# A change to a kernel

A Trainium2 kernel in Tile. Each change is traced through the code before it is run; then its result is given, and at the end why.

## The inputs

From the reference program:

~~~python
D_MODEL = 1024
BATCH = 1
SEQ = 1024
DEPTH = 2
N_A = max(1, DEPTH // 2)
N_B = DEPTH - N_A
HGRN_HEADS = 8
HGRN_DK = D_MODEL // HGRN_HEADS
HGRN_DV = D_MODEL // HGRN_HEADS
HGRN_FDIM = HGRN_HEADS * HGRN_DK
HGRN_CHUNK = 16
SB_HEADS = 8
SB_HEAD_DIM = 128
SB_DIM = SB_HEADS * SB_HEAD_DIM
SB_QBLOCK = 128
PEER_HEADS = 4
PEER_NKEYS = 128
PEER_N = PEER_NKEYS * PEER_NKEYS
PEER_DK = 256
PEER_TOPK = 16
PEER_TOKEN_BLOCK = 128
NORM_EPS = 1e-6
kernel_name = 'hgrn2_stickbreak_peer_yoco'
_drawn_inputs = setup_inputs
def setup_inputs(seed: int = 0) -> dict:
    key = jax.random.key(seed)
    ks = jax.random.split(key, 22)
    D = D_MODEL
    def nrm(k, shape, std):
        return jax.random.normal(k, shape, jnp.float32) * std
    return {
        'x': nrm(ks[0], (BATCH, SEQ, D), 1.0),
        'c': nrm(ks[1], (BATCH, D), 1.0),
        'ada_w': nrm(ks[2], (DEPTH, D, 6 * D), 0.5 * D ** -0.5),
        'ada_b': nrm(ks[3], (DEPTH, 6 * D), 0.02),
        'norm_mix_g': 1.0 + nrm(ks[4], (DEPTH, D), 0.02),
        'norm_ffn_g': 1.0 + nrm(ks[5], (DEPTH, D), 0.02),
        'hgrn_w_in': nrm(ks[6], (N_A, D, 2 * HGRN_FDIM + 2 * D), D ** -0.5),
        'hgrn_lb_logits': nrm(ks[7], (N_A + 1, HGRN_FDIM), 0.5),
        'hgrn_onorm_g': 1.0 + nrm(ks[8], (N_A, D), 0.02),
        'hgrn_w_out': nrm(ks[9], (N_A, D, D), D ** -0.5),
        'kv_ada_w': nrm(ks[10], (D, 2 * D), 0.5 * D ** -0.5),
        'kv_ada_b': nrm(ks[11], (2 * D,), 0.02),
        'kv_norm_g': 1.0 + nrm(ks[12], (D,), 0.02),
        'kv_w': nrm(ks[13], (D, 2 * SB_DIM), D ** -0.5),
        'sb_w_q': nrm(ks[14], (N_B, D, SB_DIM), D ** -0.5),
        'sb_w_out': nrm(ks[15], (N_B, SB_DIM, D), SB_DIM ** -0.5),
        'peer_w_q': nrm(ks[16], (DEPTH, D, PEER_HEADS * PEER_DK), D ** -0.5),
        'peer_subkeys': nrm(ks[17], (DEPTH, PEER_HEADS, 2, PEER_NKEYS, PEER_DK // 2), (PEER_DK // 2) ** -0.5),
        'peer_u': nrm(ks[18], (DEPTH, PEER_N, D), D ** -0.5),
        'peer_v': nrm(ks[19], (DEPTH, PEER_N, D), PEER_HEADS ** -0.5),
        'final_norm_g': 1.0 + nrm(ks[20], (D,), 0.02),
    }
def setup_inputs(seed=0):
    import zlib
    import numpy as np
    out = dict(_drawn_inputs(seed))
    spreads = {}
    factors = {'norm_mix_g': 6.387,
     'norm_ffn_g': 37.152,
     'hgrn_lb_logits': 3.934,
     'hgrn_onorm_g': 8.0,
     'kv_ada_b': 6.29,
     'kv_norm_g': 28.028,
     'final_norm_g': 8.099}
    for name, (base, spread) in spreads.items():
        noise = np.random.default_rng([zlib.crc32(name.encode()), seed]).standard_normal(out[name].shape)
        drawn = base * np.exp(spread * noise) if base else spread * noise
        out[name] = __import__('jax').numpy.asarray(drawn.astype(out[name].dtype))
    for name, factor in factors.items():
        out[name] = (out[name] * factor).astype(out[name].dtype)
    return out
~~~

## The kernel

This version passes the check below.

~~~python
import math
from contextlib import ExitStack, nullcontext
import numpy as np
import concourse.bass as bass
import concourse.tile as tile
from concourse import mybir
from concourse.masks import make_identity
from concourse._compat import with_exitstack
F32 = mybir.dt.float32
BF16 = mybir.dt.bfloat16
I32 = mybir.dt.int32
U32 = mybir.dt.uint32
AF = mybir.ActivationFunctionType
ALU = mybir.AluOpType
PSUM = bass.MemoryType.PSUM
DRAM = bass.MemoryType.DRAM
EPS = 1e-6
G0 = [[0, 1], [2, 3, 4], [5, 6, 7]]
G1 = [[0, 1, 2, 3], [4, 5, 6, 7]]
GH, GMAX = 3, 4
TAIL = 2
PRE = 0
FREE = 1
LEAD, RLEAD = 100, 60
NC = 2
NEG = -3.0e38
T0, PERIOD = 305.0, 207.0
W0 = [(5, 230), (250, T0 + 2 * PERIOD - 25), (T0 + 1.8 * PERIOD, T0 + 5 * PERIOD - 60)]
W1 = [(T0 + 4.7 * PERIOD, T0 + 8.2 * PERIOD), (T0 + 7.9 * PERIOD, T0 + 11.8 * PERIOD)]
@with_exitstack
def tile_model(ctx, tc, x, cin, small, ada, w_in, w_out, kvada, kvw, sbq, sbo, wq, subk, tab0, tab1, out):
    nc = tc.nc
    V, S, G, T = nc.vector, nc.scalar, nc.gpsimd, nc.tensor
    cp = ctx.enter_context(tc.tile_pool(name="cp", bufs=1))
    sp = ctx.enter_context(tc.tile_pool(name="sp", bufs=1))
    bp = ctx.enter_context(tc.tile_pool(name="bp", bufs=1))
    pp = ctx.enter_context(tc.tile_pool(name="pp", bufs=1, space=PSUM))
    dp = ctx.enter_context(tc.tile_pool(name="dp", bufs=1, space=DRAM))
    BUFS = dict(wt=4, h=8, T=2, K=2, g=7, hn2=1, hq=2, gs=1, st=1)
    PBUFS = dict(ps=2, pj=2, po=1, pq=1, va=2)
    seq = [0]
    def unit(tag, shape=(128, 1024)):
        seq[0] += 1
        return bp.tile(list(shape), F32, tag=tag, name=f"{tag}_{seq[0]}", bufs=BUFS[tag])
    spare_half = []
    def half_tile():
        if not spare_half:
            t = unit("g", (128, 2048))
            spare_half.extend([t[:, 0:1024], t[:, 1024:2048]])
        return spare_half.pop(0)
    def ktile():
        return unit("K", (128, 4096))
    def group_tile(n=GMAX):
        t = unit("T", (128, 1024 * GMAX))
        spare = [t[:, 1024 * i:1024 * i + 1024] for i in range(n, GMAX)]
        return t[:, 0:1024 * n].rearrange("p (k t) -> p k t", k=8), spare
    def parts(t):
        return [t[:, 1024 * i:1024 * i + 1024] for i in range(4)]
    def at(t):
        tc.cur_priority = int(20 * t) + 10
    def sm(tag, shape, dt=F32, bufs=2):
        seq[0] += 1
        return sp.tile(list(shape), dt, tag=tag, name=f"{tag}_{seq[0]}", bufs=bufs)
    def bank(tag="ps"):
        seq[0] += 1
        return pp.tile([128, 512], F32, tag=tag, name=f"{tag}_{seq[0]}", bufs=PBUFS[tag])
    last = {}
    def after(key):
        return tc.issue_after(last[key]) if key in last else nullcontext()
    def load(dst, ap):
        last["load"] = nc.sync.dma_start(out=dst, in_=ap).ins
    def hold(ap, places):
        if not places:
            return wload(ap)
        t = places.pop(0)
        load(t, ap)
        return t.rearrange("p (k n) -> p k n", k=8)
    def wload(ap, tag="wt", shape=(128, 8, 128)):
        t = unit(tag, shape)
        load(t if len(shape) == 2 else t.rearrange("p k n -> p (k n)"), ap)
        return t
    crow, trow = unit("wt", (128, 1024))[0:1, :], unit("wt", (128, 1024))[0:1, :]
    nc.sync.dma_start(out=crow, in_=cin)
    sml = cp.tile([128, small.shape[1]], F32, name="sml")
    nc.sync.dma_start(out=sml, in_=small)
    adab = sml[:, 8:104]
    nmg, nfg = sml[:, 104:120], sml[:, 120:136]
    kvg, kvb = sml[:, 136:144], sml[:, 144:160]
    fin = sml[:, 184:192]
    ong, lbl = sml[:, 160:168], sml[:, 168:184]
    ident = cp.tile([128, 128], F32, name="ident")
    make_identity(nc, ident)
    anti = cp.tile([128, 128], F32, name="anti")
    G.memset(anti, 0.0)
    G.affine_select(out=anti, in_=anti, compare_op=ALU.not_equal, fill=1.0, base=-127, pattern=[[1, 128]], channel_multiplier=1)
    ones = cp.tile([128, 128], F32, name="ones")
    G.memset(ones, 1.0)
    nhalf = cp.tile([128, GH, 8], F32, name="nhalf")
    G.memset(nhalf, -0.5)
    iota16 = cp.tile([128, 16], F32, name="iota16")
    G.iota(iota16, pattern=[[1, 16]], base=0, channel_multiplier=0, allow_small_or_imprecise_dtypes=True)
    amask = cp.tile([128, 128], I32, name="amask")
    neg = cp.tile([128, 1], F32, name="neg")
    G.memset(neg, -1.0)
    start = cp.tile([128, GH * 8, 16], BF16, name="start")
    G.memset(start, 0.0)
    G.memset(start[:, :, 0:1], 1.0)
    delta = cp.tile([128, 32], F32, name="delta")
    G.memset(delta, 0.0)
    for i in range(4):
        G.affine_select(out=delta, in_=delta, compare_op=ALU.not_equal, fill=1.0, base=-32 * i, pattern=[[-1, 32]], channel_multiplier=1)
    def zero_where(t, pattern, base, cm, op):
        G.affine_select(out=t, in_=t, compare_op=op, fill=0.0, base=base, pattern=pattern, channel_multiplier=cm)
    mk = []
    for lvl in range(3):
        m = sm("qr", [128, 128 * GMAX], bufs=1)[:, 0:128]
        G.memset(m, 1.0)
        if lvl == 0:
            zero_where(m, [[1, 128]], 0, -1, ALU.is_ge)
            v3 = m.rearrange("p (c j) -> p c j", j=16)
            zero_where(v3, [[-16, 8], [0, 16]], 0, 1, ALU.is_ge)
        else:
            B = 16 << (lvl - 1)
            v3 = m.rearrange("p (c two j) -> p c two j", two=2, j=B)
            G.memset(v3[:, :, 0, :], 0.0)
            z = v3[:, :, 1, :]
            n = 128 // (2 * B)
            zero_where(z, [[-2 * B, n], [0, B]], 0, 1, ALU.is_ge)
            zero_where(z, [[2 * B, n], [0, B]], B - 1, -1, ALU.is_ge)
        mi = cp.tile([128, 128], I32, name=f"mk{lvl}")
        V.tensor_copy(mi, m)
        mk.append(mi)
    m = sm("qr", [128, 128 * GMAX], bufs=1)[:, 0:128]
    G.memset(m, 0.0)
    G.affine_select(out=m, in_=m, compare_op=ALU.is_gt, fill=1.0, base=-127, pattern=[[1, 128]], channel_multiplier=1)
    V.tensor_copy(amask, m)
    NSC = 2
    scTs = []
    for i in range(NSC):
        t = cp.tile([128, 128], F32, name=f"scT{i}")
        G.memset(t, 0.0)
        scTs.append(t)
    hts = [unit("h") for _ in range(8)]
    def row_bcast(col, k0, n, tag):
        ps = bank(tag)
        for k in range(n):
            T.transpose(ps[:, 128 * k:128 * k + 128], col[:, k0 + k:k0 + k + 1].to_broadcast([128, 128]), ident)
        return ps
    S.activation(trow, crow, AF.Tanh, scale=0.5)
    V.scalar_tensor_tensor(crow, trow, 1.0, crow, op0=ALU.add, op1=ALU.mult)
    act_c = unit("hn2")
    for half in range(2):
        c = slice(512 * half, 512 * half + 512)
        ps = bank()
        T.matmul(ps, lhsT=ones[0:1, :], rhs=crow[:, c], start=True, stop=True)
        S.activation(act_c[:, c], ps, AF.Copy, scale=0.5)
    lb = cp.tile([128, 8], F32, name="lb")
    fb = cp.tile([128, 8], F32, name="fb")
    fa = cp.tile([128, 8], F32, name="fa")
    onh = cp.tile([128, 8], F32, name="onh")
    V.tensor_sub(lb, lbl[:, 0:8], lbl[:, 8:16])
    S.activation(lb, lb, AF.Sigmoid)
    V.tensor_scalar(out=fb, in0=lb, scalar1=-0.5, scalar2=0.5, op0=ALU.mult, op1=ALU.add)
    V.tensor_scalar(out=fa, in0=lb, scalar1=0.5, scalar2=0.5, op0=ALU.mult, op1=ALU.add)
    V.tensor_scalar_mul(onh, ong, 0.5)
    modc = [cp.tile([128, 48], F32, name=f"modc{l}") for l in range(2)]
    modk = cp.tile([128, 16], F32, name="modk")
    def mod_cols(dst, src_ap, n, bias, tags):
        acc = sm("macc", [128, 16])
        for g in range(n):
            w = tags[g % len(tags)]
            w = half_tile() if isinstance(w, str) else w
            load(w, src_ap[g])
            V.scalar_tensor_tensor(w, w, 1.0, act_c, op0=ALU.mult, op1=ALU.mult, accum_out=acc[:, g:g + 1])
        V.tensor_add(dst[:, 0:n], acc[:, 0:n], bias)
    LATE = ["half"]
    def mod(l, m, tags):
        mod_cols(modc[l][:, 8 * m:8 * m + 8], ada[l, 8 * m:8 * m + 8], 8, adab[:, 48 * l + 8 * m:48 * l + 8 * m + 8], tags)
    def fold_gain(scale, gain):
        V.scalar_tensor_tensor(scale, scale, 1.0, gain, op0=ALU.add, op1=ALU.mult)
    def mods_mix(l, tags):
        mod(l, 0, tags[:8])
        mod(l, 1, tags[-8:])
        fold_gain(modc[l][:, 8:16], nmg[:, 8 * l:8 * l + 8])
    def mods_ffn(l):
        mod(l, 2, LATE)
        mod(l, 3, LATE)
        mod(l, 4, LATE)
        fold_gain(modc[l][:, 32:40], nfg[:, 8 * l:8 * l + 8])
    def mods_out(l):
        mod(l, 5, LATE)
    def rstd_of(src, scratch, tag):
        n = len(scratch)
        ss = sm(f"ss_{tag}", [128, 2])
        for i, t in enumerate(scratch):
            S.activation(t, src[:, 1024 // n * i:1024 // n * (i + 1)], AF.Square, accum_out=ss[:, i:i + 1])
        r = sm(f"rstd_{tag}", [128, 1])
        if n == 2:
            G.tensor_tensor(out=ss[:, 0:1], in0=ss[:, 0:1], in1=ss[:, 1:2], op=ALU.add)
        G.tensor_scalar(out=r, in0=ss[:, 0:1], scalar1=1.0 / 1024, scalar2=EPS, op0=ALU.mult, op1=ALU.add)
        G.tensor_tensor(out=r, in0=r, in1=nhalf[:, 0, 0:1], op=ALU.pow)
        return r
    def normed(h, dst):
        r = rstd_of(h, [dst], "mix")
        S.activation(dst, h, AF.Copy, scale=r)
        return dst
    def normed_blocks(blocks):
        return [normed(hts[b], t) for b, t in zip(blocks, parts(ktile()))]
    def norm_T(hs, dst, scale, shift, rev=False):
        for half in range(2):
            ps = bank()
            for j in range(4):
                k = 4 * half + j
                if rev:
                    T.matmul(ps[:, 128 * j:128 * j + 128], lhsT=hs[:, 128 * k:128 * k + 128], rhs=anti, start=True, stop=True)
                else:
                    T.transpose(ps[:, 128 * j:128 * j + 128], hs[:, 128 * k:128 * k + 128], ident)
            for j in range(4):
                k = 4 * half + j
                src = ps[:, 128 * j:128 * j + 128]
                if j % 2:
                    last["norm"] = S.activation(dst[:, k, :], src, AF.Identity, scale=scale[:, k:k + 1], bias=shift[:, k:k + 1]).ins
                else:
                    V.tensor_scalar(out=dst[:, k, :], in0=src, scalar1=scale[:, k:k + 1], scalar2=shift[:, k:k + 1], op0=ALU.mult, op1=ALU.add)
    def blk(i):
        return slice(128 * i, 128 * i + 128)
    def mix_row(l, half):
        g = unit("gs", (128, 512))
        S.copy(g, row_bcast(modc[l], 16 + 4 * half, 4, "ps"))
        return g
    def mix_out(oT, blocks, w_ap, l, t0, t1):
        n = len(blocks)
        at(t0)
        for half in range(2):
            at(t0 + (t1 - t0) * half / 2)
            gsb = mix_row(l, half)
            ws = [wload(w_ap[4 * half + c]) for c in range(4)]
            for i, b in enumerate(blocks):
                at(t0 + (t1 - t0) * (half * n + i) / (2 * n))
                ps = bank()
                for c in range(4):
                    for k in range(8):
                        T.matmul(ps[:, blk(c)], lhsT=oT[:, k, blk(i)], rhs=ws[c][:, k, :], start=(k == 0), stop=(k == 7))
                V.tensor_tensor(out=ps, in0=gsb, in1=ps, op=ALU.mult)
                hh = hts[b][:, 512 * half:512 * half + 512]
                V.tensor_tensor(out=hh, in0=hh, in1=ps, op=ALU.add)
    state = unit("st", (128, 8, 128))
    G.memset(state, 0.0)
    R = {}
    sc_i = [0]
    def hgrn_group(blocks, t0, t1):
        at(t0)
        d = t1 - t0
        n = len(blocks)
        hT, _ = group_tile(n)
        for b in blocks:
            if b in G0[0]:
                load(hts[b], x[blk(b), :])
            else:
                with tc.issue_after(last["w_in"]):
                    load(hts[b], x[blk(b), :])
        with after("norm0"):
            hss = normed_blocks(blocks)
        for i, hs in enumerate(hss):
            norm_T(hs, hT[:, :, blk(i)], modc[0][:, 8:16], modc[0][:, 0:8])
        oT, spare = group_tile(n)
        last["w_in"] = last["load"]
        r8 = sm("r8", [128, GH, 8])
        for hd in range(8):
            at(t0 + 0.67 * d * hd / 8)
            hgrn_head(n, hd, hT, oT, r8, [])
            if hd == 3:
                gsb = [mix_row(0, 0)]
            if hd % 4 == 3:
                norm_heads(n, hd // 4, oT, r8)
        last["w_in"] = last["load"]
        mix_route(oT, blocks, gsb, spare, t0 + 0.67 * d, t1)
    def mix_route(oT, blocks, gsb, spare, t0, t1):
        n = len(blocks)
        d = t1 - t0
        when = [t0 + d * (0.2 + 0.8 * i / n) for i in range(n)]
        at(t0)
        hT, spare2 = group_tile(n)
        held = spare + spare2 + parts(ktile())
        early_ws = []
        if blocks == G0[0]:
            work = [hts[7 - i] for i in range(n)]
            early_ws = hts[2:6]
        else:
            p = parts(ktile())
            work = p[:n]
            held += hts[blocks[-1] + 1:] + p[n:]
            early_ws = held[8:]
        ws = []
        def part_mix(half, i):
            b = blocks[i]
            ps = bank()
            for c in range(4):
                for k in range(8):
                    T.matmul(ps[:, blk(c)], lhsT=oT[:, k, blk(i)], rhs=ws[c][:, k, :], start=(k == 0), stop=(k == 7))
            V.tensor_tensor(out=ps, in0=gsb[half], in1=ps, op=ALU.mult)
            hh = hts[b][:, 512 * half:512 * half + 512]
            V.tensor_tensor(out=hh, in0=hh, in1=ps, op=ALU.add)
        early = 1 if len(held) >= 8 else n
        for half in range(2):
            at(t0)
            ws[:] = [hold(w_out[4 * half + c], early_ws if half else []) for c in range(4)]
            if half == 0:
                for i in range(n):
                    part_mix(0, i)
                gsb.append(mix_row(0, 1))
        for i in range(early):
            part_mix(1, i)
        wqs = []
        for j in range(8):
            at(when[0])
            wqs.append(hold(wq[0, j], held))
        skt = wload(subk[0])
        last["wq"] = last["load"]
        for i, b in enumerate(blocks):
            if early <= i + 1 < n:
                at(when[i] + 0.1 * d / n)
                part_mix(1, i + 1)
            at(when[i])
            with after("norm") if i else nullcontext():
                hs = normed(hts[b], work[i])
            norm_T(hs, hT[:, :, blk(i)], modc[0][:, 32:40], modc[0][:, 24:32])
            sc = work[i].rearrange("p (j m) -> p j m", j=8)
            for j in range(8):
                ps = bank("pj")
                for k in range(8):
                    T.matmul(ps[:, 0:128], lhsT=wqs[j][:, k, :], rhs=hT[:, k, blk(i)], start=(k == 0), stop=(k == 7))
                qr = sm("qr", [128, 128 * GMAX], bufs=1)
                S.copy(qr[:, 0:128], ps[:, 0:128])
                ps = bank()
                T.matmul(ps[:, 0:128], lhsT=qr[:, 0:128], rhs=skt[:, j, :], start=True, stop=True)
                c = S.copy(sc[:, j], ps[:, 0:128])
                if i == 0 and j == 7:
                    norm7.append(c.ins)
                if i == 0 and j == FREE:
                    last["norm0"] = c.ins
                    norm00.append(c.ins)
            with after("best") if i else nullcontext():
                best_of(0, b, sc)
            best0.append(last["best"])
    def best_of(l, b, sc):
        eg = sm("eg", [128, 2, 64], bufs=GMAX)
        for j in range(8):
            if j % 2 == 0:
                s, ix = sm("s", [128, 2, 16]), sm("ix", [128, 2, 16], U32)
            top16(s[:, j % 2, :], ix[:, j % 2, :], sc[:, j], sc[:, j])
            if j % 2:
                pick(eg, j // 2, s, ix)
        R[l, b] = route(l, b, eg)
    def norm_heads(n, half, oT, r8):
        r = r8[:, 0:n, 4 * half:4 * half + 4]
        V.tensor_scalar(out=r, in0=r, scalar1=1.0 / 128, scalar2=EPS, op0=ALU.mult, op1=ALU.add)
        G.tensor_tensor(out=r, in0=r, in1=nhalf[:, 0:n, 0:4], op=ALU.pow)
        for i in range(n):
            ps = bank()
            for j in range(4):
                T.transpose(ps[:, blk(j)], r8[:, i, 4 * half + j:4 * half + j + 1].to_broadcast([128, 128]), ident)
            o = oT[:, 4 * half:4 * half + 4, blk(i)]
            last["tail"] = V.tensor_tensor(out=o, in0=o, in1=ps.rearrange("p (a t) -> p a t", a=4), op=ALU.mult).ins
    def hgrn_head(n, hd, hT, oT, r8, tags):
        W = 128 * n
        kt = ktile()
        q1, q2, q3, q0, k0, P, kd, k1, vv, k2 = (kt[:, 128 * GH * i:128 * GH * i + W] for i in range(10))
        thq, thf, thg = q1, q2, q3
        fg, kk, k3, kT = k0, k1, P, P
        gt = oT[:, hd, 0:W]
        sq = k2
        for m in range(4):
            w = wload(w_in[hd, m], tags[m] if m < len(tags) else "wt")
            ps = bank("pj")
            pw = ps[:, 0:W]
            if m != 2:
                for k in range(8):
                    T.matmul(pw, lhsT=w[:, k, :], rhs=hT[:, k, 0:W], start=(k == 0), stop=(k == 7))
            else:
                for i in range(n):
                    for k in range(8):
                        T.matmul(ps[:, blk(i)], lhsT=hT[:, k, blk(i)], rhs=w[:, k, :], start=(k == 0), stop=(k == 7))
            if m == 0:
                S.activation(thf, pw, AF.Tanh, scale=0.5)
                S.activation(fg, thf, AF.Identity, scale=fb[:, hd:hd + 1], bias=fa[:, hd:hd + 1])
                V.tensor_scalar_max(fg, fg, lb[:, hd:hd + 1])
                S.activation(kk, fg, AF.Copy, scale=-0.5, bias=0.5)
                V.tensor_tensor_scan(out=P, data0=start[:, 0:8 * n].rearrange("p c j -> p (c j)"), data1=fg, initial=1.0, op0=ALU.max, op1=ALU.mult)
                V.reciprocal(out=kd, in_=P)
                V.tensor_tensor(out=kd, in0=kd, in1=kk, op=ALU.mult)
            elif m == 1:
                S.activation(thq, pw, AF.Tanh, scale=0.5)
                V.scalar_tensor_tensor(q0, thq, 1.0, pw, op0=ALU.add, op1=ALU.mult)
                V.tensor_tensor(out=q0, in0=q0, in1=P, op=ALU.mult)
            elif m == 2:
                S.copy(vv, pw)
            else:
                S.activation(thg, pw, AF.Tanh, scale=0.5)
                V.scalar_tensor_tensor(gt, thg, 1.0, pw, op0=ALU.add, op1=ALU.mult)
        F = sm("F", [128, 6, GH * 8], bufs=1)
        L32, L64, L128 = sm("L32", [128, GH * 4]), sm("L64", [128, GH * 2]), sm("L128", [128, GH])
        Pc = P.rearrange("p (c two j) -> p c two j", two=2, j=16)
        Le, Lo = Pc[:, :, 0, 15], Pc[:, :, 1, 15]
        a32, a64 = (t.rearrange("p (c two) -> p c two", two=2)[:, 0:m] for t, m in ((L32, 2 * n), (L64, n)))
        G.tensor_tensor(out=L32[:, 0:4 * n], in0=Le, in1=Lo, op=ALU.mult)
        G.tensor_tensor(out=L64[:, 0:2 * n], in0=a32[:, :, 0], in1=a32[:, :, 1], op=ALU.mult)
        G.tensor_tensor(out=L128[:, 0:n], in0=a64[:, :, 0], in1=a64[:, :, 1], op=ALU.mult)
        def fac(i, a):
            return F[:, i, 0:8 * n].rearrange("p (m a c) -> p m a c", a=2, c=a)
        f1, g1, f2, g2, f3, g3 = fac(0, 1), fac(3, 1), fac(1, 2), fac(4, 2), fac(2, 4), fac(5, 4)
        f1w, g1w, f2w, g2w = fac(0, 2), fac(3, 2), fac(1, 4), fac(4, 4)
        G.memset(f1[:, :, 0, 0], 1.0)
        G.tensor_copy(f1[:, :, 1, 0], Le)
        G.tensor_copy(g1[:, :, 0, 0], L32[:, 0:4 * n])
        G.tensor_copy(g1[:, :, 1, 0], Lo)
        for t, tw, g, gw, L, m, c in ((f2, f1w, g2, g1w, a32, 2 * n, 2), (f3, f2w, g3, g2w, a64, n, 4)):
            G.tensor_copy(t[:, :, 0, :], tw[:, :, 0, :])
            G.tensor_tensor(out=t[:, :, 1, :], in0=tw[:, :, 1, :], in1=L[:, :, 0:1].to_broadcast([128, m, c]), op=ALU.mult)
            G.tensor_copy(g[:, :, 1, :], gw[:, :, 1, :])
            G.tensor_tensor(out=g[:, :, 0, :], in0=gw[:, :, 0, :], in1=L[:, :, 1:2].to_broadcast([128, m, c]), op=ALU.mult)
        def scaled(eng, o, i, f):
            r = "p (c j) -> p c j"
            eng.tensor_tensor(out=o.rearrange(r, j=16), in0=i.rearrange(r, j=16), in1=f.to_broadcast([128, 8 * n, 16]), op=ALU.mult)
        scaled(V, k0, kd, P.rearrange("p (c j) -> p c j", j=16)[:, :, 15:16])
        scaled(G, q1, q0, F[:, 0, 0:8 * n, None])
        scaled(G, k1, kd, F[:, 3, 0:8 * n, None])
        scaled(G, q2, q0, F[:, 1, 0:8 * n, None])
        scaled(G, k2, kd, F[:, 4, 0:8 * n, None])
        scaled(G, q3, q0, F[:, 2, 0:8 * n, None])
        scaled(G, k3, kd, F[:, 5, 0:8 * n, None])
        pk = bank()
        for i in range(n):
            T.transpose(pk[:, blk(i)], k3[:, blk(i)], ident)
        S.copy(kT, pk[:, 0:W])
        hp = bank("po")
        po, pss = hp[:, 0:384], hp[:, 384:384 + GH]
        for i in range(n):
            c = blk(i)
            c0 = slice(128 * i, 128 * i + 64)
            c1 = slice(128 * i + 64, 128 * i + 128)
            ps = bank()
            T.matmul(ps[:, 0:128], lhsT=kd[:, c], rhs=q0[:, c], start=True, stop=True)
            T.matmul(ps[:, 128:256], lhsT=k0[:, c], rhs=q0[:, c], start=True, stop=True)
            T.matmul(ps[:, 256:384], lhsT=k1[:, c], rhs=q1[:, c], start=True, stop=True)
            T.matmul(ps[0:64, 384:448], lhsT=k2[:, c0], rhs=q2[:, c1], start=True, stop=True)
            sT = scTs[sc_i[0] % NSC]
            sc_i[0] += 1
            for lvl in range(3):
                V.copy_predicated(sT, mk[lvl], ps[:, 128 * lvl:128 * lvl + 128])
            S.copy(sT[0:64, 64:128], ps[0:64, 384:448])
            T.matmul(po[:, c], lhsT=vv[:, c], rhs=sT, start=True, stop=False)
            T.matmul(po[:, c], lhsT=state[:, hd, :], rhs=q3[:, c], start=False, stop=True)
            pst = bank()[:, 0:128]
            T.matmul(pst, lhsT=kT[:, c], rhs=vv[:, c], start=True, stop=True)
            V.scalar_tensor_tensor(state[:, hd, :], state[:, hd, :], L128[:, i:i + 1], pst, op0=ALU.mult, op1=ALU.add)
        S.activation(sq, po[:, 0:W], AF.Square)
        V.scalar_tensor_tensor(oT[:, hd, 0:W], po[:, 0:W], onh[:, hd:hd + 1], gt, op0=ALU.mult, op1=ALU.mult)
        for i in range(n):
            T.matmul(pss[:, i:i + 1], lhsT=sq[:, blk(i)], rhs=ones[:, 0:1], start=True, stop=True)
        V.tensor_copy(r8[:, 0:n, hd], pss[:, 0:n])
    norm00, norm7, best0 = [], [], []
    def route_group(l, blocks, t0, t1):
        at(t0)
        n = len(blocks)
        skt = wload(subk[l])
        hT, _ = group_tile()
        for i, hs in enumerate(normed_blocks(blocks)):
            norm_T(hs, hT[:, :, blk(i)], modc[l][:, 32:40], modc[l][:, 24:32])
        t = ktile()
        sc = [t[:, 1024 * i:1024 * i + 1024].rearrange("p (j m) -> p j m", j=8) for i in range(n)]
        for j in range(8):
            at(t0 + 0.4 * (t1 - t0) * j / 8)
            w = wload(wq[l, j])
            ps = bank("pj")
            for k in range(8):
                T.matmul(ps[:, 0:128 * n], lhsT=w[:, k, :], rhs=hT[:, k, 0:128 * n], start=(k == 0), stop=(k == 7))
            qr = sm("qr", [128, 128 * GMAX], bufs=1)
            S.copy(qr[:, 0:128 * n], ps[:, 0:128 * n])
            ps = bank()
            for i in range(n):
                T.matmul(ps[:, blk(i)], lhsT=qr[:, blk(i)], rhs=skt[:, j, :], start=True, stop=True)
            for i in range(n):
                S.copy(sc[i][:, j], ps[:, blk(i)])
        for i, b in enumerate(blocks):
            at(t0 + (t1 - t0) * (0.1 + 0.9 * i / n))
            best_of(l, b, sc[i])
    def top16(val, idx, src, work):
        V.max(out=val[:, 0:8], in_=src)
        V.max_index(out=idx[:, 0:8], in_max=val[:, 0:8], in_values=src)
        V.match_replace(out=work, in_to_replace=val[:, 0:8], in_values=src, imm_value=NEG)
        V.max(out=val[:, 8:16], in_=work)
        V.max_index(out=idx[:, 8:16], in_max=val[:, 8:16], in_values=work)
    def pick(eg, h, s, ix):
        cand = sm("cand", [128, 16, 16], bufs=1)
        V.tensor_tensor(out=cand, in0=s[:, 0, :, None].to_broadcast([128, 16, 16]), in1=s[:, 1, None, :].to_broadcast([128, 16, 16]), op=ALU.add)
        src = cand.rearrange("p a b -> p (a b)")
        flat = sm("flat", [128, 16], U32)
        top16(eg[:, 1, 16 * h:16 * h + 16], flat, src, src)
        ixf, hlf = sm("ixf", [128, 2, 16]), sm("hlf", [128, 2, 16])
        V.tensor_copy(ixf, ix)
        hl = sm("hl", [128, 2, 16], U32)
        V.tensor_scalar(out=hl[:, 0], in0=flat, scalar1=4, op0=ALU.logical_shift_right, scalar2=None)
        V.tensor_scalar(out=hl[:, 1], in0=flat, scalar1=15, op0=ALU.bitwise_and, scalar2=None)
        V.tensor_copy(hlf, hl)
        oh = sm("oh", [128, 2, 16, 16], bufs=1)
        V.tensor_tensor(out=oh, in0=hlf[:, :, :, None].to_broadcast([128, 2, 16, 16]), in1=iota16[:, None, None, :].to_broadcast([128, 2, 16, 16]), op=ALU.is_equal)
        V.tensor_tensor(out=oh, in0=oh, in1=ixf[:, :, None, :].to_broadcast([128, 2, 16, 16]), op=ALU.mult)
        e12 = sm("e12", [128, 2, 16])
        V.tensor_reduce(out=e12, in_=oh, axis=mybir.AxisListType.X, op=ALU.add)
        last["best"] = V.scalar_tensor_tensor(eg[:, 0, 16 * h:16 * h + 16], e12[:, 0], 128.0, e12[:, 1], op0=ALU.mult, op1=ALU.add).ins
    def route(l, b, eg):
        best = eg[:, 1, :].rearrange("p (h k) -> p h k", h=4)
        mx = sm("mx", [128, 4])
        V.tensor_copy(mx, best[:, :, 0])
        V.tensor_tensor(out=best, in0=best, in1=mx[:, :, None].to_broadcast([128, 4, 16]), op=ALU.subtract)
        S.activation(best, best, AF.Exp)
        sm4 = sm("sm4", [128, 4])
        V.tensor_reduce(out=sm4, in_=best, axis=mybir.AxisListType.X, op=ALU.add)
        V.reciprocal(out=sm4, in_=sm4)
        V.tensor_tensor(out=best, in0=best, in1=sm4[:, :, None].to_broadcast([128, 4, 16]), op=ALU.mult)
        return eg
    def spread(l, b):
        eg = R[l, b]
        ps = bank("pq")
        p4 = ps[:, 0:128].rearrange("p (a q i) -> p a q i", a=2, q=4)
        for q in range(4):
            for j in range(4):
                T.matmul(p4[32 * j:32 * j + 32, :, q, :], lhsT=ident[:, 32 * q:32 * q + 32], rhs=eg[:, :, 16 * j:16 * j + 16], start=True, stop=True)
        ev = sm("ev", [128, 4, 16], I32)
        V.tensor_copy(ev, p4[:, 0])
        gt = sm("gt", [128, 4, 16])
        V.tensor_copy(gt, p4[:, 1])
        return ev, gt
    hn2s, hqs, idx, gates, finrow, vas = {}, {}, {}, {}, [], {}
    def full_row(col, t):
        for k in (0, 4):
            S.copy(t[:, 128 * k:128 * k + 512], row_bcast(col, k, 4, "pq"))
        return t
    def quarter_rows(col):
        t = sm("bg", [128, 256], bufs=1)
        for k in (0, 4):
            ps = row_bcast(col, k, 4, "pq")
            for c in (k // 2, k // 2 + 1):
                p = slice(32 * c, 32 * c + 32)
                S.copy(t[p, :], ps[p, 256 * (c % 2):256 * (c % 2) + 256])
        return t
    def peer_input(l, b):
        h = hts[b]
        hn2 = unit("hn2")
        r = rstd_of(h, [hn2], "ffn")
        if l + b:
            for half_ in range(2):
                c = slice(512 * half_, 512 * half_ + 512)
                V.scalar_tensor_tensor(hn2[:, c], h[:, c], r, row_bcast(modc[l], 32 + 4 * half_, 4, "pq"), op0=ALU.mult, op1=ALU.mult)
                V.tensor_tensor(out=hn2[:, c], in0=hn2[:, c], in1=row_bcast(modc[l], 24 + 4 * half_, 4, "pq"), op=ALU.add)
        else:
            S.activation(hn2, h, AF.Copy, scale=r)
            G.tensor_tensor(out=hn2, in0=hn2, in1=first_rows[0], op=ALU.mult)
            G.tensor_tensor(out=hn2, in0=hn2, in1=first_rows[1], op=ALU.add)
        hn2s[l, b] = hn2
    def pos(l, b, i):
        return T0 + PERIOD * (8 * l + b + i / 64) - LEAD
    def peer_start(l, b):
        at(pos(l, b, 0) - RLEAD)
        if l == b == 1:
            finrow.append(full_row(fin, unit("st")))
        peer_input(l, b)
        idx[l, b] = spread(l, b)
    def peer_rep(l, b, q):
        at(pos(l, b, 16 * q) - (20 if q else RLEAD))
        hn2 = hn2s[l, b]
        t = unit("hq")
        for j in range(4):
            S.copy(t[32 * j:32 * j + 32, :], hn2[32 * q:32 * q + 32, :])
        hqs[l, b, q] = t
        if b == q == 0:
            gates[l] = quarter_rows(modc[l][:, 40:48])
    def peer_quarter(l, b, q):
        tab = (tab0, tab1)[l]
        hq = hqs.pop((l, b, q))
        ev, gt = idx[l, b]
        h = hts[b]
        va = bank("va")
        for c in range(0, 16, NC):
            at(pos(l, b, 16 * q + c))
            if c % 4 == 0:
                dg = sm("dg", [128, 4, 32])
                V.tensor_tensor(out=dg, in0=delta[:, None, :].to_broadcast([128, 4, 32]), in1=gt[:, q, c:c + 4, None].to_broadcast([128, 4, 32]), op=ALU.mult)
            hid, wt, sel = sm("hid", [128, NC], bufs=4), sm("w", [128, NC], bufs=3), sm("sel", [128, NC, 32], bufs=3)
            ts = []
            for k in range(NC):
                t = unit("g", (128, 2048))
                G.indirect_dma_start(out=t, out_offset=None, in_=tab, in_offset=bass.IndirectOffsetOnAxis(ap=ev[:, q, c + k:c + k + 1], axis=0))
                u = t[:, 0:1024]
                V.scalar_tensor_tensor(u, u, 1.0, hq, op0=ALU.mult, op1=ALU.mult, accum_out=hid[:, k:k + 1])
                ts.append(t)
            S.activation(wt, hid, AF.Gelu)
            for k in range(NC):
                S.activation(sel[:, k, :], dg[:, c % 4 + k, :], AF.Copy, scale=wt[:, k:k + 1])
            for k in range(NC):
                for m in range(4):
                    T.matmul(va[32 * m:32 * m + 32, 0:256], lhsT=sel[:, k, :], rhs=ts[k][:, 1024 + 256 * m:1280 + 256 * m], start=(c + k == 0), stop=(c + k == 15))
        V.tensor_tensor(out=va[:, 0:256], in0=gates[l], in1=va[:, 0:256], op=ALU.mult)
        for m in range(4):
            hh = h[32 * q:32 * q + 32, 256 * m:256 * m + 256]
            V.tensor_tensor(out=hh, in0=hh, in1=va[32 * m:32 * m + 32, 0:256], op=ALU.add)
        if q == 3 and l == 1:
            r = rstd_of(h, [bank("pq"), bank("pq")], "out")
            V.scalar_tensor_tensor(h, h, r, finrow[0], op0=ALU.mult, op1=ALU.mult)
            nc.sync.dma_start(out=out[blk(b), :], in_=h)
    kD = dp.tile([8, 128, 8, 128], F32, name="kD")
    vD = dp.tile([8, 128, 8, 128], F32, name="vD")
    def attn_group(blocks, t0, t1):
        at(t0)
        d = t1 - t0
        n = len(blocks)
        W = 128 * n
        r0 = 7 - blocks[-1]
        old = slice(r0 + n, 8)
        hs = normed_blocks(blocks)
        hT, _ = group_tile()
        for i in range(n):
            norm_T(hs[i], hT[:, :, blk(i)], modc[1][:, 8:16], modc[1][:, 0:8])
        qT, _ = group_tile()
        for j in range(8):
            at(t0 + d * (0.02 + 0.09 * j / 8))
            w = wload(sbq[j])
            ps = bank("pj")
            for k in range(8):
                T.matmul(ps[:, 0:W], lhsT=w[:, k, :], rhs=hT[:, k, 0:W], start=(k == 0), stop=(k == 7))
            S.copy(qT[:, j, 0:W], ps[:, 0:W])
        hT, _ = group_tile()
        for i in range(n):
            norm_T(hs[i], hT[:, :, blk(n - 1 - i)], modk[:, 8:16], modk[:, 0:8], rev=True)
        for hd in range(8):
            at(t0 + d * (0.12 + 0.58 * hd / 8))
            kt = ktile()
            kh, vh, th, st = parts(kt)
            kh, vh = (t.rearrange("p (a t) -> p a t", a=8) for t in (kh, vh))
            for j, t, spill in ((hd, kh, kD), (8 + hd, vh, vD)):
                w = wload(kvw[j])
                if blocks[0] > 0:
                    nc.sync.dma_start(out=t[:, old, :], in_=spill[hd, :, old, :])
                ps = bank("pj")
                if j < 8:
                    for k in range(8):
                        T.matmul(ps[:, 0:W], lhsT=w[:, k, :], rhs=hT[:, k, 0:W], start=(k == 0), stop=(k == 7))
                else:
                    for i in range(n):
                        for k in range(8):
                            T.matmul(ps[:, blk(i)], lhsT=hT[:, k, blk(i)], rhs=w[:, k, :], start=(k == 0), stop=(k == 7))
                S.copy(t[:, r0:r0 + n, :], ps[:, 0:W].rearrange("p (i t) -> p i t", i=n))
                if blocks[-1] < 7:
                    nc.sync.dma_start(out=spill[hd, :, r0:r0 + n, :], in_=t[:, r0:r0 + n, :])
            for i, b in enumerate(blocks):
                attn_head(b, qT[:, hd, blk(i)], kh, vh, th, st)
        mix_out(qT, blocks, sbo, 1, t0 + 0.7 * d, t0 + 0.8 * d)
        route_group(1, blocks, t0 + 0.8 * d, t1)
    def attn_head(b, qT, kh, vh, th, st):
        n = b + 1
        L = 128 * n
        for h0 in range(0, n, 4):
            m = min(4, n - h0)
            ps = bank("pj")
            i0 = 7 - b + h0
            o = ps[:, 0:128 * m]
            T.matmul(o, lhsT=qT, rhs=kh[:, i0:i0 + m, :].rearrange("p a t -> p (a t)"), start=True, stop=True)
            S.activation(th[:, 128 * h0:128 * (h0 + m)], o, AF.Tanh, scale=0.5 / math.sqrt(128.0))
        V.copy_predicated(th[:, 0:128], amask, neg.to_broadcast([128, 128]))
        V.memset(st[:, 0:1], 1.0)
        V.tensor_scalar(out=st[:, 1:L], in0=th[:, 0:L - 1], scalar1=-0.5, scalar2=0.5, op0=ALU.mult, op1=ALU.add)
        V.tensor_tensor_scan(out=st[:, 1:L], data0=st[:, 1:L], data1=ones[:, 0:1].to_broadcast([128, L - 1]), initial=1.0, op0=ALU.mult, op1=ALU.mult)
        V.scalar_tensor_tensor(th[:, :L], th[:, :L], 1.0, st[:, :L], op0=ALU.add, op1=ALU.mult)
        po = bank("po")
        for h0 in range(0, n, 4):
            m = min(4, n - h0)
            ps = bank()
            for j in range(m):
                T.transpose(ps[:, blk(j)], th[:, blk(h0 + j)], ident)
            S.copy(st[:, 128 * h0:128 * (h0 + m)], ps[:, 0:128 * m])
        for j in range(n):
            T.matmul(po[:, 0:128], lhsT=vh[:, 7 - b + j, :], rhs=st[:, blk(j)], start=(j == 0), stop=(j == n - 1))
        S.activation(qT, po[:, 0:128], AF.Copy, scale=0.5)
    def late_mods():
        mods_out(0)
        mod_cols(modk, kvada, 16, kvb, LATE)
        fold_gain(modk[:, 8:16], kvg)
        mods_mix(1, LATE)
        mod(1, 2, LATE)
        for m in range(3, 6 - TAIL):
            mod(1, m, LATE)
    def tail_mods():
        with after("tail"), after("wq"):
            for m in range(6 - TAIL, 6):
                mod(1, m, LATE)
            fold_gain(modc[1][:, 32:40], nfg[:, 8:16])
    at(0)
    mods_mix(0, ["half"] * 8 + hts[2:] + parts(ktile())[:2])
    at(30)
    mods_ffn(0)
    at(60)
    late_mods()
    for grp, w in zip(G0, W0):
        hgrn_group(grp, *w)
        if grp is G0[0]:
            at(240)
            tail_mods()
    at(200)
    t = unit("g", (128, 2048))
    first_rows = [full_row(modc[0][:, c:c + 8], t[:, 1024 * i:1024 * i + 1024]) for i, c in enumerate((32, 24))]
    order = [(l, b) for l in range(2) for b in range(8)]
    with tc.issue_after(norm00[0]):
        peer_start(*order[0])
    peer_rep(*order[0], 0)
    for n, (l, b) in enumerate(order):
        for q in range(4):
            if q < 3:
                peer_rep(l, b, q + 1)
            elif n < 15:
                peer_start(*order[n + 1])
                peer_rep(*order[n + 1], 0)
            peer_quarter(l, b, q)
        for grp, w in zip(G1, W1):
            if l == 0 and grp[-1] == b:
                attn_group(grp, *w)
def chunked(w):
    k, n = w.shape
    return w.reshape(8, 128, n // 128, 128).transpose(2, 1, 0, 3).reshape(n // 128, 128, 1024)
def chunked_cols(w):
    k, n = w.shape
    return w.T.reshape(n // 128, 128, 1024)
def cols(v):
    return v.reshape(-1, 128).T
def layout(x, c, ada_w, ada_b, norm_mix_g, norm_ffn_g, hgrn_w_in, hgrn_lb_logits, hgrn_onorm_g, hgrn_w_out,
           kv_ada_w, kv_ada_b, kv_norm_g, kv_w, sb_w_q, sb_w_out, peer_w_q, peer_subkeys, peer_u, peer_v, final_norm_g):
    small = np.concatenate([cols(c), cols(ada_b), cols(norm_mix_g), cols(norm_ffn_g), cols(kv_norm_g), cols(kv_ada_b),
                            cols(hgrn_onorm_g), cols(hgrn_lb_logits), cols(final_norm_g)], axis=1)
    win = chunked(hgrn_w_in[0]).reshape(4, 8, 128, 1024)[[1, 0, 2, 3]].transpose(1, 0, 2, 3)
    return [
        x.reshape(1024, 1024), c, small, np.stack([chunked_cols(ada_w[0]), chunked_cols(ada_w[1])]), win, chunked(hgrn_w_out[0]),
        chunked_cols(kv_ada_w), chunked(kv_w), chunked(sb_w_q[0]), chunked(sb_w_out[0]),
        np.stack([chunked(peer_w_q[0]), chunked(peer_w_q[1])]),
        peer_subkeys.transpose(0, 4, 1, 2, 3).reshape(2, 128, 1024),
        np.concatenate([peer_u[0], peer_v[0]], axis=1), np.concatenate([peer_u[1], peer_v[1]], axis=1),
    ]
_NAMES = ["x", "c", "small", "ada", "w_in", "w_out", "kvada", "kvw", "sbq", "sbo", "wq", "subk", "tab0", "tab1"]
def build(nc, arrs):
    import concourse.tile as _tile
    feed, args = {}, []
    def put(name, a):
        a = np.ascontiguousarray(a)
        feed[f"in_{name}_dram"] = a
        return nc.dram_tensor(f"in_{name}_dram", a.shape, mybir.dt.from_np(a.dtype), kind="ExternalInput").ap()
    for name, a in zip(_NAMES, arrs):
        if isinstance(a, tuple):
            args.append(tuple(put(f"{name}{i}", p) for i, p in enumerate(a)))
        else:
            args.append(put(name, a))
    args.append(nc.dram_tensor("out_0_dram", (1024, 1024), F32, kind="ExternalOutput").ap())
    with _tile.TileContext(nc, schedule_with_timeline_sim=True) as tc:
        tile_model(tc, *args)
    return feed
def kernel(**inputs):
    import concourse.bacc as _bacc
    from concourse.bass_utils import run_bass_kernel_spmd as _run
    arrs = layout(**{k: np.asarray(v) for k, v in inputs.items()})
    nc = _bacc.Bacc("TRN2", target_bir_lowering=False, num_devices=1)
    feed = build(nc, arrs)
    r = _run(nc, [feed], core_ids=[0])
    return r.results[0]["out_0_dram"].reshape(1, 1024, 1024)
~~~

## The check

Each version is built for the chip and then run in the instruction-level simulator with its race detector on. The run must end, and the outputs must be finite and agree with the reference within bounds. A version can fail by a data race, a semaphore race, a deadlock, NaN or inf, wrong values, a read of memory that it has not written, or a refusal by the build. The simulator fills memory that was never written with NaN and refuses most reads of bytes that still belong to an earlier tile. Tile gives a tile its slot at its first write; tiles of one tag take their slots in the order in which the code first writes them, while other ready work may be reordered; a deadlock over slots is found when the kernel is built.

## Change 1, to the kernel above

~~~diff
--- before.py
+++ after.py
@@ -16,17 +16,16 @@
 DRAM = bass.MemoryType.DRAM
 EPS = 1e-6
 G0 = [[0, 1], [2, 3, 4], [5, 6, 7]]
-G1 = [[0, 1, 2, 3], [4, 5, 6, 7]]
-GH, GMAX = 3, 4
-TAIL = 2
+G1 = [[0, 1, 2], [3, 4, 5], [6, 7]]
+GH, GMAX = 3, 3
 PRE = 0
 FREE = 1
 LEAD, RLEAD = 100, 60
 NC = 2
 NEG = -3.0e38
-T0, PERIOD = 305.0, 207.0
-W0 = [(5, 230), (250, T0 + 2 * PERIOD - 25), (T0 + 1.8 * PERIOD, T0 + 5 * PERIOD - 60)]
-W1 = [(T0 + 4.7 * PERIOD, T0 + 8.2 * PERIOD), (T0 + 7.9 * PERIOD, T0 + 11.8 * PERIOD)]
+T0, PERIOD = 265.0, 207.0
+W0 = [(5, 240), (210, T0 + 2 * PERIOD - 25), (T0 + 1.8 * PERIOD, T0 + 5 * PERIOD - 60)]
+W1 = [(T0 + 4.7 * PERIOD, T0 + 7.7 * PERIOD), (T0 + 7.2 * PERIOD, T0 + 10.7 * PERIOD), (T0 + 9.7 * PERIOD, T0 + 13.6 * PERIOD)]
 @with_exitstack
 def tile_model(ctx, tc, x, cin, small, ada, w_in, w_out, kvada, kvw, sbq, sbo, wq, subk, tab0, tab1, out):
     nc = tc.nc
@@ -36,7 +35,7 @@
     bp = ctx.enter_context(tc.tile_pool(name="bp", bufs=1))
     pp = ctx.enter_context(tc.tile_pool(name="pp", bufs=1, space=PSUM))
     dp = ctx.enter_context(tc.tile_pool(name="dp", bufs=1, space=DRAM))
-    BUFS = dict(wt=4, h=8, T=2, K=2, g=7, hn2=1, hq=2, gs=1, st=1)
+    BUFS = dict(wt=4, h=8, T=2, K=3, g=6, hn2=1, hq=2, gs=1, st=1)
     PBUFS = dict(ps=2, pj=2, po=1, pq=1, va=2)
     seq = [0]
     def unit(tag, shape=(128, 1024)):
@@ -148,7 +147,7 @@
         return ps
     S.activation(trow, crow, AF.Tanh, scale=0.5)
     V.scalar_tensor_tensor(crow, trow, 1.0, crow, op0=ALU.add, op1=ALU.mult)
-    act_c = unit("hn2")
+    act_c = hts[7]
     for half in range(2):
         c = slice(512 * half, 512 * half + 512)
         ps = bank()
@@ -169,7 +168,8 @@
         acc = sm("macc", [128, 16])
         for g in range(n):
             w = tags[g % len(tags)]
-            w = half_tile() if isinstance(w, str) else w
+            if isinstance(w, str):
+                w = half_tile() if w == "half" else unit("wt", (128, 1024))
             load(w, src_ap[g])
             V.scalar_tensor_tensor(w, w, 1.0, act_c, op0=ALU.mult, op1=ALU.mult, accum_out=acc[:, g:g + 1])
         V.tensor_add(dst[:, 0:n], acc[:, 0:n], bias)
@@ -269,6 +269,18 @@
         for hd in range(8):
             at(t0 + 0.67 * d * hd / 8)
             hgrn_head(n, hd, hT, oT, r8, [])
+            if blocks == G0[1]:
+                m = 2 + hd // 2
+                if hd % 2 == 0:
+                    acc1 = sm("macc", [128, 16])
+                for g in range(4 * (hd % 2), 4 * (hd % 2) + 4):
+                    w = unit("wt")
+                    load(w, ada[1, 8 * m + g])
+                    V.scalar_tensor_tensor(w, w, 1.0, act_c, op0=ALU.mult, op1=ALU.mult, accum_out=acc1[:, g:g + 1])
+                if hd % 2:
+                    V.tensor_add(modc[1][:, 8 * m:8 * m + 8], acc1[:, 0:8], adab[:, 48 + 8 * m:56 + 8 * m])
+                    if m == 4:
+                        fold_gain(modc[1][:, 32:40], nfg[:, 8:16])
             if hd == 3:
                 gsb = [mix_row(0, 0)]
             if hd % 4 == 3:
@@ -284,8 +296,8 @@
         held = spare + spare2 + parts(ktile())
         early_ws = []
         if blocks == G0[0]:
-            work = [hts[7 - i] for i in range(n)]
-            early_ws = hts[2:6]
+            work = [hts[6 - i] for i in range(n)]
+            early_ws = hts[2:5]
         else:
             p = parts(ktile())
             work = p[:n]
@@ -344,7 +356,7 @@
                 best_of(0, b, sc)
             best0.append(last["best"])
     def best_of(l, b, sc):
-        eg = sm("eg", [128, 2, 64], bufs=GMAX)
+        eg = sm("eg", [128, 2, 64], bufs=4)
         for j in range(8):
             if j % 2 == 0:
                 s, ix = sm("s", [128, 2, 16]), sm("ix", [128, 2, 16], U32)
@@ -682,30 +694,18 @@
         for j in range(n):
             T.matmul(po[:, 0:128], lhsT=vh[:, 7 - b + j, :], rhs=st[:, blk(j)], start=(j == 0), stop=(j == n - 1))
         S.activation(qT, po[:, 0:128], AF.Copy, scale=0.5)
-    def late_mods():
-        mods_out(0)
-        mod_cols(modk, kvada, 16, kvb, LATE)
-        fold_gain(modk[:, 8:16], kvg)
-        mods_mix(1, LATE)
-        mod(1, 2, LATE)
-        for m in range(3, 6 - TAIL):
-            mod(1, m, LATE)
-    def tail_mods():
-        with after("tail"), after("wq"):
-            for m in range(6 - TAIL, 6):
-                mod(1, m, LATE)
-            fold_gain(modc[1][:, 32:40], nfg[:, 8:16])
     at(0)
-    mods_mix(0, ["half"] * 8 + hts[2:] + parts(ktile())[:2])
-    at(30)
+    mods_mix(0, ["half"] * 8 + hts[2:7] + parts(ktile())[:3])
+    at(60)
     mods_ffn(0)
-    at(60)
-    late_mods()
+    at(150)
+    mods_out(0)
+    at(240)
+    mod_cols(modk, kvada, 16, kvb, LATE)
+    fold_gain(modk[:, 8:16], kvg)
+    mods_mix(1, LATE)
     for grp, w in zip(G0, W0):
         hgrn_group(grp, *w)
-        if grp is G0[0]:
-            at(240)
-            tail_mods()
     at(200)
     t = unit("g", (128, 2048))
     first_rows = [full_row(modc[0][:, c:c + 8], t[:, 1024 * i:1024 * i + 1024]) for i, c in enumerate((32, 24))]
~~~

### Trace

1. The hunks in order.
   - Constants: G1 becomes three groups, GMAX goes from 4 to 3, TAIL goes, and T0, W0 and W1 (priorities) change.
   - BUFS: K goes from 2 to 3 and g from 7 to 6. Tag wt stays at 4.
   - `act_c = hts[7]` replaces an hn2 tile.
   - `mod_cols` gains a wt branch for strings other than "half".
   - `hgrn_group`: for blocks [2,3,4], each head streams four `ada[1]` chunks through wt into `acc1`.
   - `mix_route`, first group: work is hts[6], hts[5]; early_ws is hts[2:5].
   - `eg` gets bufs=4 literally, its old value.
   - `late_mods` and `tail_mods` go; their calls are inlined or moved into the heads.

2. Space. K adds one 16 KiB tile per partition. Tag g loses one 8 KiB tile. T shrinks from two 16 KiB tiles to two 12 KiB tiles, which saves 8 KiB. The net is zero, and `qr` shrinks by 512 bytes. No growth, so no refusal on that ground.

3. Does anything overwrite `act_c` in hts[7] before its last read? It is written by the two `S.activation(act_c[:, c], ...)`. The mods before the loop read it; the tags `hts[2:7]` leave it out. In group [0,1], work is hts[6], hts[5] and early_ws is hts[2], hts[3], hts[4]. The last reads are in head 7 of group [2,3,4]. The first overwrite is `held += hts[blocks[-1] + 1:]`, that is hts[5:], in that group's `mix_route`, later in the code. Tile orders a write after earlier reads, so this closes.

4. Are all modulation columns still produced? Layer 0: 0 and 1 from `mods_mix(0, ...)`, 2 to 4 from `mods_ffn(0)`, 5 from `mods_out(0)`. Layer 1: 0 and 1 from `mods_mix(1, LATE)`; in the heads, `m = 2 + hd // 2` gives 2, 2, 3, 3, 4, 4, 5, 5, with g 0..3 and then 4..7. The bias slice 48+8m matches `48 * l + 8 * m`. The fold for m=4 comes at hd=5. Nothing is missing, and attention reads them later in the code.

5. `mods_mix(0, ...)` tags: 8 strings + 5 h tiles + 3 K parts = 16. `tags[:8]` is all "half" and `tags[-8:]` is eight distinct tiles. Legal.

6. `group_tile(n)` with GMAX=3 returns `range(n, 3)` spare parts: one for n=2, none for n=3. It was two and one before. These feed `held`, so `mix_route` must be counted for each group.

7. Group [0,1]: held = 1 + 1 + 4 = 6. `early = 1 if len(held) >= 8 else n` gives 2, so both `part_mix(1, i)` come before the weight loads. Half-1 weights: three in hts[2:5] and the fourth, with `places` empty, from `wload` in wt. The wq loads take 6 held places and 2 wt, and skt takes 1 wt. The most needed together is 2 + 1 = 3 for routing, and the half-1 weight's readers are earlier in the code. Four slots suffice.

8. Group [2,3,4]: spare is empty and spare2 is empty. `held = spare + spare2 + parts(ktile())` is 4. Then `held += hts[5:] + p[3:]` adds 3 + 1, which makes 8. `early_ws = held[8:]` is now empty; with the old constants held was 10 and early_ws had two places. `early` is 1, since 8 >= 8.

9. Slots of wt from there. Half 0 takes four wt tiles, and they end with `part_mix(0, 0..2)`. Half 1: `hold(w_out[4 * half + c], early_ws if half else [])` with an empty list calls `wload` four times, so `ws[0..3]` fill all four slots. Only `part_mix(1, 0)` runs before the routing weights. The wq loads take the eight held places. Then `skt = wload(subk[0])` is a fifth wt tile, and its first write needs one of the four ws tiles released.

10. Who releases a ws tile? Each `part_mix` reads all four `ws[c]`, so none is free until the last one, `part_mix(1, 2)`. The condition `early <= i + 1 < n`, with early 1 and n 3, gives: i=0 → `part_mix(1, 1)`; i=1 → `part_mix(1, 2)`; i=2 → none. So the last reader is written after the whole score loop of block 2 (i=0), and that loop reads skt in `T.matmul(ps[:, 0:128], lhsT=qr[:, 0:128], rhs=skt[:, j, :], ...)`.

11. Can `part_mix(1, 2)` be moved ahead of that loop? Its operands oT and ws do not depend on skt. It opens with `ps = bank()`, tag "ps", whose first write is its matmul. Tiles of one tag are first written in code order. The eight score banks of i=0 are also `bank()`, tag "ps", written earlier in the code, and each one's first write is the matmul with `rhs=skt`. So the ps tile of `part_mix(1, 2)` cannot be first written before those matmuls.

12. The cycle: skt's load waits for a wt slot; the slot waits for `part_mix(1, 2)`; that waits for its turn in tag ps behind the block-2 score matmuls; those wait for skt. No priority or latency breaks it. With two wt weights, as the old counts gave, skt would have had a free slot; here it has none.

13. Does something earlier in the wt order free a slot instead? The ada chunks and w_in weights have readers earlier in the code, so they drain. They add no fifth slot. The cycle stands.

14. Remaining places. Group [5,6,7]: held = 4 + 0 + 1 = 5, early = 3, so all half-1 mixes precede skt; wq uses 3 wt and skt 1, exactly four. `hgrn_head` needs 10·384 = 3840 of 4096 columns. Attention: r0 = 5, 2, 0; old = 5:8 for the second group and 2:8 for the third, all spilled before; the `blocks[0] > 0` guard skips the empty first slice. Scores in `route_group` use n ≤ 3 parts of a K tile, and `qr` is 384 wide. These close.

15. Weighing. The only fault found is the slot cycle in `mix_route` for blocks [2,3,4]. It is independent of the schedule and is met while the kernel is built, before any value is computed. The forecast is a deadlock over the wt slots, found by the build.

Verdict before the run: it deadlocks (chance of passing: 4 in 100).

### Result

The version deadlocked.

~~~text
DeadlockException: Deadlock detected!
Tile F_879_5095 (needed by I-5102, InstMemset from kernel.py::425) is waiting for a slot of tag 'F' of pool 'sp' (bufs=1); all of that tag's slots are held by F_858_4941.
Tile wt_629_3885 (needed by I-3886, InstDMACopy from kernel.py::70) is waiting for a slot of tag 'wt' of pool 'bp' (bufs=4); all of that tag's slots are held by wt_624_3834, wt_625_3836, wt_626_3838, wt_627_3840.
Tile hn2_1790_9724 (needed by I-9726, InstActivation from kernel.py::196) is waiting for a slot of tag 'hn2' of pool 'bp' (bufs=1); all of that tag's slots are held by hn2_1596_8829.
Tile qr_639_3969 (needed by I-3970, InstTensorCopy from kernel.py::346) is waiting for a slot of tag 'qr' of pool 'sp' (bufs=1); all of that tag's slots are held by qr_636_3955.
Tile pj_644_3988 (needed by I-3989, InstMatmult from kernel.py::344) is waiting for a slot of tag 'pj' of pool 'pp' (bufs=2); all of that tag's slots are held by pj_638_3960, pj_641_3974.
Tile hq_1698_9302 (needed by I-9303, InstTensorCopy from kernel.py::587) is waiting for a slot of tag 'hq' of pool 'bp' (bufs=2); all of that tag's slots are held by hq_1606_8880, hq_1652_9091.
If the tiles on a line above must be live at the same time, raise bufs= for their tag or give some of them another tag.
  line 769, in kernel: feed = build(nc, arrs)
  line 761, in build: with _tile.TileContext(nc, schedule_with_timeline_sim=True) as tc:
~~~

## Trying a fix

Steps 8 to 12 found it: wt_624 to wt_627 are the half-1 weights, wt_629 is skt, and qr_639 and pj_644 queue behind it. One repair is to place the last weight readers before skt's load whenever no held place remains beyond wq's eight.

~~~diff
--- before.py
+++ after.py
@@ -314,5 +314,5 @@
             hh = hts[b][:, 512 * half:512 * half + 512]
             V.tensor_tensor(out=hh, in0=hh, in1=ps, op=ALU.add)
-        early = 1 if len(held) >= 8 else n
+        early = 1 if len(held) > 8 else n
         for half in range(2):
             at(t0)
~~~

For blocks [2,3,4] held is 8, so early becomes 3: every part_mix(1, i) precedes skt and its readers in tag ps, and the four weights drain. The other groups, with 6 and 5 held places, already took this branch. No tile, count or space total changes. What remains is a fault the deadlock hid, perhaps in the three attention groups or in the four eg slots; their order was followed and showed no cycle. Chance of passing: 87 in 100.

The patched version passed the check.

The run confirms the cause: one changed comparison passes, though the patched version was not run on a chip. It cures the fault for the check by moving the last weight readers ahead of `skt`'s load. It gives up the deferral of `part_mix(1, 1)` and `part_mix(1, 2)` into the loop over the blocks for blocks [2,3,4]. With 6, 8 and 5 places, `early` is now n in all three groups. The check found no other place to mend.

## Why change 1 failed

The deciding rule is the one stated with the check: tiles of one tag are first written in code order, so work that is ready cannot take a "ps" bank ahead of score matmuls written earlier. Before the change, the spare parts of the four-block `group_tile` protected these lines. They gave blocks [2,3,4] two places beyond the eight for `wq`, so two half-1 weights stayed out of wt and `skt` had a slot.

On a chip. The build stops while the instructions are being ordered, so no program exists and nothing reaches a chip.

The trace in hindsight. The forecast was right. Step 8's count decided it, 8 places against the former 10, with steps 10 to 12 closing the cycle. Recounted, step 7's 6 places, step 14's 5 places and its four wt tiles agree. The failing build stopped before any value existed, so it settles none of the closures on `act_c` or the modulation columns; the patched version keeps those lines, and it passed.

To carry over. When a change shrinks a tile whose spare parts serve as extra buffers, recount for each group how many loads fall back to the shared tag. Where the loads outnumber the tag's slots, check for each further load that the last reader of some holder does not itself wait for that load, given first-write order in the other tags.
